# A change to a kernel

A Trainium2 kernel in Tile. Each change is traced through the code before it is run; then its result is given, and at the end why.

## The inputs

From the reference program:

~~~python
D_MODEL = 1024
BATCH = 1
SEQ = 2048
DEPTH = 1
HEAD_DIM = 64
SB_HEADS = 8
SB_WIDTH = SB_HEADS * HEAD_DIM
DIFF_HEADS = 4
DIFF_QK_WIDTH = DIFF_HEADS * 2 * HEAD_DIM
DIFF_V_DIM = 2 * HEAD_DIM
DIFF_WIDTH = DIFF_HEADS * DIFF_V_DIM
BLOCK_Q = 128
NORM_EPS = 1e-6
SPLIT_SIZES = (SB_WIDTH, SB_WIDTH, SB_WIDTH, SB_WIDTH,
               DIFF_QK_WIDTH, DIFF_QK_WIDTH, DIFF_WIDTH, DIFF_WIDTH,
               D_MODEL, D_MODEL)
IN_COLS = sum(SPLIT_SIZES)
kernel_name = "stickbreak_diffattn_gated_hybrid"
_drawn_inputs = setup_inputs
def setup_inputs(seed: int = 0) -> dict:
    key = jax.random.key(seed)
    ks = jax.random.split(key, 14)
    f32 = jnp.float32
    nrm = lambda k, shape, s: jax.random.normal(k, shape, f32) * s
    return {
        "x": nrm(ks[0], (BATCH, SEQ, D_MODEL), 1.0),
        "pre_norm_g": 1.0 + nrm(ks[1], (DEPTH, D_MODEL), 0.02),
        "w_in": nrm(ks[2], (DEPTH, D_MODEL, IN_COLS), D_MODEL ** -0.5),
        "b_gate": nrm(ks[3], (DEPTH, 2 * D_MODEL), 0.02),
        "lambda_q1": nrm(ks[4], (DEPTH, HEAD_DIM), 0.1),
        "lambda_k1": nrm(ks[5], (DEPTH, HEAD_DIM), 0.1),
        "lambda_q2": nrm(ks[6], (DEPTH, HEAD_DIM), 0.1),
        "lambda_k2": nrm(ks[7], (DEPTH, HEAD_DIM), 0.1),
        "subln_g": 1.0 + nrm(ks[8], (DEPTH, DIFF_V_DIM), 0.02),
        "w_o_sb": nrm(ks[9], (DEPTH, SB_WIDTH, D_MODEL), SB_WIDTH ** -0.5),
        "w_o_diff": nrm(ks[10], (DEPTH, DIFF_WIDTH, D_MODEL), DIFF_WIDTH ** -0.5),
        "w_out": nrm(ks[11], (DEPTH, D_MODEL, D_MODEL), D_MODEL ** -0.5),
        "post_norm_g": 1.0 + nrm(ks[12], (DEPTH, D_MODEL), 0.02),
    }
def setup_inputs(seed=0):
    import zlib
    import numpy as np
    out = dict(_drawn_inputs(seed))
    spreads = {}
    factors = {'b_gate': 8.0,
     'lambda_k1': 3.14,
     'lambda_q2': 3.304,
     'subln_g': 4.951,
     'post_norm_g': 4.086}
    for name, (base, spread) in spreads.items():
        noise = np.random.default_rng([zlib.crc32(name.encode()), seed]).standard_normal(out[name].shape)
        drawn = base * np.exp(spread * noise) if base else spread * noise
        out[name] = __import__('jax').numpy.asarray(drawn.astype(out[name].dtype))
    for name, factor in factors.items():
        out[name] = (out[name] * factor).astype(out[name].dtype)
    return out
~~~

## The kernel

This version passes the check below.

~~~python
from contextlib import ExitStack
import concourse.bass as bass
import concourse.tile as tile
from concourse import mybir
from concourse.masks import make_identity
from concourse._compat import with_exitstack
F32 = mybir.dt.float32
F32R = mybir.dt.float32r
BF16 = mybir.dt.bfloat16
I32 = mybir.dt.int32
AF = mybir.ActivationFunctionType
ALU = mybir.AluOpType
AX = mybir.AxisListType
PSUM = bass.MemoryType.PSUM
DRAM = bass.MemoryType.DRAM
P = 128
S = 2048
DM = 1024
NC = DM // P
HALF = 1024
CH = 512
CQ = 256
NPAIR = 4
NDIFF = 4
EPS = 1e-6
LATER = 50
LATER_AV = 200
LEAD = 1
SIDES = ((2, 2, 2, 2, 2, 2, 2, 6), (2, 2, 2, 2, 2, 2, 2, 6))
SCALE = 0.125
LAMBDA_INIT = 0.2
SLOPES = [2.0 ** (-8.0 * (h + 1) / NDIFF) for h in range(NDIFF)]
BIG = 1e30
OFF = dict(sb_q=0, sb_k=512, sb_v=1024, sb_z=1536, df_q=2048, df_k=2560, df_v=3072, df_z=3584, g=4096)
def key_chunks(L):
    out, c = [], 0
    while L - c > 0:
        rest = L - c
        w = min(CH, rest)
        if CH < rest < CH + 256:
            w = rest - 256
        out.append((c, w))
        c += w
    return out
@with_exitstack
def hybrid_layer(ctx: ExitStack, tc: tile.TileContext, x, pre_g, w_in, b_gate, lq1, lk1, lq2, lk2, subln_g, w_o_sb, w_o_df, w_out, post_g, out):
    nc = tc.nc
    x2, out2, w2 = x[0], out[0], w_in[0]
    const = ctx.enter_context(tc.tile_pool(name="const", bufs=1))
    dram = ctx.enter_context(tc.tile_pool(name="dram", bufs=1, space=DRAM))
    hpool = ctx.enter_context(tc.tile_pool(name="hpool", bufs=2))
    small = ctx.enter_context(tc.tile_pool(name="small", bufs=4))
    psS = ctx.enter_context(tc.tile_pool(name="psS", bufs=3, space=PSUM))
    psT = ctx.enter_context(tc.tile_pool(name="psT", bufs=2, space=PSUM))
    psO = ctx.enter_context(tc.tile_pool(name="psO", bufs=1, space=PSUM))
    psP = ctx.enter_context(tc.tile_pool(name="psP", bufs=2, space=PSUM))
    ident = const.tile([P, P], F32, name="ident")
    make_identity(nc, ident)
    identb = const.tile([P, P], BF16, name="identb")
    nc.vector.tensor_copy(identb, ident)
    maskb = const.tile([P, P], BF16, name="maskb")
    nc.gpsimd.memset(maskb, 0.0)
    nc.gpsimd.affine_select(maskb, maskb, pattern=[[-1, P]], compare_op=ALU.is_gt, fill=-BIG, base=0, channel_multiplier=1)
    tc.cur_priority += 1000
    gpre = const.tile([P, NC], F32, name="gpre")
    bg = const.tile([P, 16], F32, name="bg")
    sg08 = const.tile([P, 1], F32, name="sg08")
    with nc.allow_non_contiguous_dma(reason="small vectors"):
        with tc.high_priority():
            nc.sync.dma_start(gpre, pre_g[0].rearrange("(c p) -> p c", p=P))
        nc.sync.dma_start(bg, b_gate[0].rearrange("(c p) -> p c", p=P))
        nc.sync.dma_start(sg08, subln_g[0].rearrange("(p o) -> p o", o=1))
    nc.vector.tensor_scalar_mul(sg08, sg08, 1.0 - LAMBDA_INIT)
    lv = const.tile([P, 4, 64], F32, name="lv")
    for i, a in enumerate((lq1, lk1, lq2, lk2)):
        nc.sync.dma_start(lv[:, i, :], a.to_broadcast((P, 64)))
    ls = const.tile([P, 8], F32, name="ls")
    lscr = const.tile([P, 64], F32, name="lscr")
    for i in range(2):
        nc.vector.tensor_tensor_reduce(lscr, lv[:, 2 * i, :], lv[:, 2 * i + 1, :], scale=1.0, scalar=0.0, op0=ALU.mult, op1=ALU.add, accum_out=ls[:, i:i + 1])
    nc.scalar.activation(ls[:, 2:4], ls[:, 0:2], AF.Sigmoid)
    nc.scalar.activation(ls[:, 4:6], ls[:, 0:2], AF.Sigmoid, scale=-1.0)
    nc.vector.reciprocal(ls[:, 4:6], ls[:, 4:6])
    nc.vector.tensor_mul(ls[:, 2:4], ls[:, 2:4], ls[:, 4:6])
    neglam = const.tile([P, 1], F32, name="neglam")
    nc.vector.tensor_sub(neglam, ls[:, 3:4], ls[:, 2:3])
    nc.vector.tensor_scalar_add(neglam, neglam, -LAMBDA_INIT)
    tc.cur_priority -= 1000
    k_dram = [dram.tile([P, HALF], F32R, name=f"k_dram{i}") for i in range(16)]
    v_dram = [dram.tile([P, 8, P], F32R, name=f"v_dram{i}") for i in range(8)]
    vd_dram = [dram.tile([P, 8, 2 * P], F32R, name=f"vd_dram{i}") for i in range(NDIFF)]
    zb_dram = [dram.tile([P, S], F32, name=f"zb_dram{i}") for i in range(NPAIR)]
    z_dram = [dram.tile([P, S], F32, name=f"z_dram{i}") for i in range(NDIFF)]
    g_dram = [dram.tile([P, S], F32, name=f"g_dram{i}") for i in range(16)]
    uh_dram = [dram.tile([P, S], F32R, name=f"uh_dram{i}") for i in range(8)]
    ul_dram = [dram.tile([P, S], F32R, name=f"ul_dram{i}") for i in range(8)]
    vcarry = const.tile([P, NPAIR], F32, name="vcarry")
    nc.vector.memset(vcarry, 0.0)
    def rsqrt(v, n, name):
        y = small.tile([P, 8], I32, name=f"{name}_y", tag="rs_y")[:, :n]
        t = small.tile([P, 8], F32, name=f"{name}_t", tag="rs_t")[:, :n]
        nc.vector.tensor_scalar(y, v.bitcast(I32), 1, None, ALU.logical_shift_right)
        nc.vector.tensor_scalar(y, y, -1.0, 1597463007.0, ALU.mult, ALU.add)
        yf = y.bitcast(F32)
        for _ in range(3):
            nc.vector.tensor_mul(t, yf, yf)
            nc.vector.scalar_tensor_tensor(t, t, -0.5, v, ALU.mult, ALU.mult)
            nc.vector.scalar_tensor_tensor(yf, t, 1.5, yf, ALU.add, ALU.mult)
        return yf
    class lane:
        def __init__(self, off):
            self.off = off
        def __enter__(self):
            tc.cur_priority = tc.cur_priority + self.off
        def __exit__(self, *e):
            tc.cur_priority = tc.cur_priority - self.off
    def copy(dst, src):
        nc.sync.dma_start(dst.bitcast(F32), src.bitcast(F32))
    def split_w(src, hi, lo, raw):
        nc.sync.dma_start(raw, src)
        nc.gpsimd.tensor_scalar(hi, raw, 1.0, 0.0, ALU.mult, ALU.add)
        nc.vector.tensor_sub(lo, raw, hi.bitcast(F32))
    early_w = {}
    def load_w(col, name):
        if col in early_w:
            return early_w.pop(col)
        hi = wpool.tile([P, 8, P], F32R, name=f"{name}_hi", tag="w_hi")
        lo = wpool.tile([P, 8, P], F32R, name=f"{name}_lo", tag="w_lo")
        src = w2[:, col:col + P].rearrange("(c p) n -> p c n", p=P)
        for k in range(2):
            cs = slice(4 * k, 4 * k + 4)
            split_w(src[:, cs, :], hi[:, cs, :], lo[:, cs, :], wpool.tile([P, 4, P], F32, name=f"{name}_raw{k}", tag="raw"))
        return hi, lo
    def mm3(ps, w, r, cs):
        n, last = 0, 3 * len(cs) - 1
        for c in cs:
            for a, b in ((w[0], r[0]), (w[0], r[1]), (w[1], r[0])):
                nc.tensor.matmul(ps, a[:, c, :], b[:, c, :], start=n == 0, stop=n == last)
                n += 1
    BUFS = {"K": 3, "V": 3, "Q": 8, "row": 4, "Th": 2, "Tl": 2, "vt": 1, "dv": 1, "zs": 3, "u": 2, "o": 1}
    apool = None
    def T(shape, dt, name, tag):
        return apool.tile(shape, dt, name=name, tag=tag, bufs=BUFS[tag])
    hT = {}
    def load_x(hf, gl, tags):
        t0 = hf * HALF + gl * CH
        ss = small.tile([P, 8], F32, name=f"xss_{hf}_{gl}", tag="xss")
        xs = []
        sqs = [T([P, CH], F32, f"xsq_{hf}_{gl}_{m}", ("vt", "dv")[m]) for m in range(2)]
        for r2 in range(2):
            xt = T([P, 2, DM], F32, f"x_{hf}_{gl}_{r2}", tags[r2])
            for k in range(2):
                r = 2 * r2 + k
                nc.sync.dma_start(xt[:, k, :], x2[t0 + r * P:t0 + (r + 1) * P, :])
                for m in range(2):
                    nc.scalar.activation(sqs[m], xt[:, k, m * CH:(m + 1) * CH], AF.Square, accum_out=ss[:, 4 * m + r:4 * m + r + 1])
                xs.append(xt[:, k, :])
        v = small.tile([P, 4], F32, name=f"xv_{hf}_{gl}", tag="xv")
        nc.vector.tensor_add(v, ss[:, 0:4], ss[:, 4:8])
        nc.vector.tensor_scalar(v, v, 1.0 / DM, EPS, ALU.mult, ALU.add)
        rstd = rsqrt(v, 4, f"xr_{hf}_{gl}")
        for r in range(4):
            nc.vector.tensor_scalar_mul(xs[r], xs[r], rstd[:, r:r + 1])
        return xs
    def build_h(hf, gl, xs):
        hh = hpool.tile([P, NC, CH], F32R, name=f"hh_{hf}_{gl}", tag="hh")
        hl = hpool.tile([P, NC, CH], F32R, name=f"hl_{hf}_{gl}", tag="hl")
        for c in range(NC):
            pool, tag = ((psP, "pj"), (psS, "S"))[c % 2]
            ps = pool.tile([P, CH], F32, name=f"hps_{hf}_{gl}_{c}", tag=tag)
            with lane(LATER):
                for r in range(4):
                    nc.tensor.transpose(ps[:, r * P:(r + 1) * P], xs[r][:, c * P:(c + 1) * P], ident)
            nc.scalar.activation(hh[:, c, :], ps, AF.Copy, scale=gpre[:, c:c + 1])
            nc.vector.scalar_tensor_tensor(hl[:, c, :], ps, gpre[:, c:c + 1], hh[:, c, :].bitcast(F32), ALU.mult, ALU.subtract)
        hT[hf, gl] = (hh, hl)
    def proj_ps(w, hf, gl, name):
        ps = psP.tile([P, CH], F32, name=name, tag="pj")
        with lane(LATER):
            mm3(ps, w, hT[hf, gl], range(NC))
        return ps
    def proj_k(st, col, hf, idx, name):
        w = load_w(col, f"{name}_w")
        ka = T([P, S], F32R, f"{name}_a", "K")
        kb = T([P, S], F32R, f"{name}_b", "K")
        st["K"] = ka, kb
        if hf:
            copy(ka[:, :HALF], k_dram[idx])
            copy(kb[:, :HALF], k_dram[idx + 1])
        for gl in range(2):
            ps = proj_ps(w, hf, gl, f"{name}_ps{gl}")
            cs = slice(hf * HALF + gl * CH, hf * HALF + (gl + 1) * CH)
            nc.scalar.activation(ka[0:64, cs], ps[0:64], AF.Copy)
            nc.vector.tensor_sub(ka[64:128, cs], ps[0:64], ka[0:64, cs].bitcast(F32))
            nc.scalar.activation(kb[64:128, cs], ps[64:128], AF.Copy)
            nc.vector.tensor_sub(kb[0:64, cs], ps[64:128], kb[64:128, cs].bitcast(F32))
            yield
        if not hf:
            copy(k_dram[idx], ka[:, :HALF])
            copy(k_dram[idx + 1], kb[:, :HALF])
    def proj_q(st, col, hf, scale, name):
        w = load_w(col, f"{name}_w")
        q = st["Q"] = [[None, None], [None, None]]
        for gl in range(2):
            ps = proj_ps(w, hf, gl, f"{name}_ps{gl}")
            q1s = [T([P, CH], F32R, f"{name}_1_{gl}_{hd}", "Q") for hd in range(2)]
            q2 = T([P, CH], F32R, f"{name}_2_{gl}", "Q")
            for hd in range(2):
                own, other = (slice(0, 64), slice(64, 128)) if hd == 0 else (slice(64, 128), slice(0, 64))
                q1 = q1s[hd]
                nc.scalar.activation(q1[own], ps[own], AF.Copy, scale=scale)
                if scale == 1.0:
                    nc.vector.tensor_sub(q2[own], ps[own], q1[own].bitcast(F32))
                else:
                    nc.vector.scalar_tensor_tensor(q2[own], ps[own], scale, q1[own].bitcast(F32), ALU.mult, ALU.subtract)
                copy(q1[other], q1[own])
                q[hd][gl] = (q1, q2[own])
            yield
    def proj_z(hf, gl, w, name):
        ps = proj_ps(w, hf, gl, name)
        sg = T([P, CH], F32, f"{name}_sg", "dv")
        nc.scalar.activation(sg, ps, AF.Sigmoid)
        zs = T([P, CH], F32, f"{name}_zs", "zs")
        nc.vector.tensor_mul(zs, ps, sg)
        return zs
    def side(hf):
        def z(d):
            w = load_w(OFF["df_z"] + d * P, f"zd{hf}{d}_w")
            for gl in range(2):
                t0 = hf * HALF + gl * CH
                zs = proj_z(hf, gl, w, f"zd{hf}{d}{gl}")
                nc.sync.dma_start(z_dram[d][:, t0:t0 + CH], zs)
                yield
        def g(k):
            w = load_w(OFF["g"] + k * P, f"g{hf}{k}_w")
            for gl in range(2):
                t0 = hf * HALF + gl * CH
                ps = proj_ps(w, hf, gl, f"g{hf}{k}{gl}")
                zs = T([P, CH], F32, f"g{hf}{k}{gl}_s", "zs")
                nc.scalar.activation(zs, ps, AF.Identity, bias=bg[:, k:k + 1])
                nc.sync.dma_start(g_dram[k][:, t0:t0 + CH], zs)
                yield
        return [z(d) for d in range(NDIFF)] + [g(k) for k in range(16)]
    def sb_project(p, hf):
        n = f"s{hf}{p}"
        st = {}
        def v():
            w = load_w(OFF["sb_v"] + p * P, f"{n}v_w")
            V = st["V"] = [T([P, 16, P], F32R, f"{n}v_{hd}", "V") for hd in range(2)]
            if hf:
                for hd in range(2):
                    copy(V[hd][:, 0:8, :], v_dram[2 * p + hd])
            for gl in range(2):
                ps = proj_ps(w, hf, gl, f"{n}v_ps{gl}")
                vt = T([P, CH], F32, f"{n}vt{gl}", "vt")
                nc.scalar.activation(vt, ps, AF.Copy)
                dv = T([P, CH], F32, f"{n}dv{gl}", "dv")
                nc.vector.tensor_sub(dv[:, 0:1], vcarry[:, p:p + 1], vt[:, 0:1])
                nc.vector.tensor_sub(dv[:, 1:], vt[:, 0:CH - 1], vt[:, 1:])
                nc.vector.tensor_copy(vcarry[:, p:p + 1], vt[:, CH - 1:])
                pt = psP.tile([P, 4, P], F32, name=f"{n}vps{gl}", tag="pj")
                with lane(LATER):
                    for b in range(4):
                        nc.tensor.transpose(pt[:, b, :], dv[:, b * P:(b + 1) * P], ident)
                b0 = hf * 8 + gl * 4
                for hd in range(2):
                    hi, lo = (slice(0, 64), slice(64, 128)) if hd == 0 else (slice(64, 128), slice(0, 64))
                    src = pt[:, :, hd * 64:(hd + 1) * 64]
                    nc.scalar.activation(V[hd][:, b0:b0 + 4, hi], src, AF.Copy)
                    nc.vector.tensor_sub(V[hd][:, b0:b0 + 4, lo], src, V[hd][:, b0:b0 + 4, hi].bitcast(F32))
                yield
            if not hf:
                for hd in range(2):
                    copy(v_dram[2 * p + hd], V[hd][:, 0:8, :])
        def z():
            w = load_w(OFF["sb_z"] + p * P, f"{n}z_w")
            for gl in range(2):
                t0 = hf * HALF + gl * CH
                zs = proj_z(hf, gl, w, f"{n}z{gl}")
                nc.sync.dma_start(zb_dram[p][:, t0:t0 + CH], zs)
                yield
        return [proj_q(st, OFF["sb_q"] + p * P, hf, 1.0, f"{n}q"), proj_k(st, OFF["sb_k"] + p * P, hf, 2 * p, f"{n}k"), v(), z()], st
    def store_u(u, idx, t0, name):
        uh = T([P, CH], F32R, f"{name}_uh", "Th")
        ul = T([P, CH], F32R, f"{name}_ul", "Tl")
        nc.scalar.activation(uh, u, AF.Copy)
        nc.vector.tensor_sub(ul, u, uh.bitcast(F32))
        copy(uh_dram[idx][:, t0:t0 + CH], uh)
        copy(ul_dram[idx][:, t0:t0 + CH], ul)
    def load_z(z, t0, name):
        zt = T([P, CH], F32, name, "zs")
        nc.sync.dma_start(zt, z[:, t0:t0 + CH])
        return zt
    def qk(ps, K, q, qs, c0, ww, hd, last=True):
        own = slice(64 * hd, 64 * hd + 64)
        nc.tensor.matmul(ps[:, :ww], q[0][:, qs], K[:, c0:c0 + ww], start=True, stop=False)
        nc.tensor.matmul(ps[:, :ww], q[1][:, qs], K[own, c0:c0 + ww], start=False, stop=last)
    def sb_group(p, hf, hd, gl, K, V, q, u):
        n = f"a{hf}{p}{hd}{gl}"
        G = 2 * hf + gl
        O = psO.tile([P, CH], F32, name=f"{n}_O", tag="O")
        prev = None
        for kc in range(G, -1, -1):
            R = T([P, 4, CH], F32, f"{n}_R{kc}", "row")
            for r in range(4):
                w = P * (r + 1) if kc == G else CH
                ww = max(w, 256)
                qs = slice(r * P, (r + 1) * P)
                ps = psS.tile([P, CH], F32, name=f"{n}_S{kc}{r}", tag="S")
                qk(ps, K, q, qs, kc * CH, ww, hd, kc != G)
                if kc == G:
                    nc.tensor.matmul(ps[:, qs], identb, maskb, start=False, stop=True)
                if r % 2 == 0:
                    bg_ = T([P, 4, CH], F32, f"{n}_b{kc}{r}", "row")
                b, g = bg_[:, 2 * (r % 2), :w], bg_[:, 2 * (r % 2) + 1, :w]
                nc.scalar.activation(b, ps[:, :w], AF.Sigmoid, scale=SCALE)
                nc.scalar.activation(g, ps[:, :w], AF.Sigmoid, scale=-SCALE)
                init = 0.0 if kc == G else prev[:, r, 0:1]
                nc.vector.tensor_tensor_scan(R[:, r, :w][:, ::-1], g[:, ::-1], b[:, ::-1], init, ALU.mult, ALU.subtract)
            prev = R
            for j in range(4):
                r0 = j if kc == G else 0
                pt = psT.tile([P, CH], F32, name=f"{n}_T{kc}{j}", tag="T")
                for r in range(r0, 4):
                    nc.tensor.transpose(pt[:, r * P:(r + 1) * P], R[:, r, j * P:(j + 1) * P], ident)
                hi = T([P, CH], F32R, f"{n}_h{kc}{j}", "Th")
                lo = T([P, CH], F32R, f"{n}_l{kc}{j}", "Tl")
                c0, m0 = r0 * P, min(r0 * P, 256)
                if m0 < c0:
                    nc.gpsimd.memset(hi[:, m0:c0].bitcast(F32), 0.0)
                    nc.gpsimd.memset(lo[:, m0:c0].bitcast(F32), 0.0)
                nc.scalar.activation(hi[:, c0:], pt[:, c0:], AF.Copy)
                nc.vector.tensor_sub(lo[:, c0:], pt[:, c0:], hi[:, c0:].bitcast(F32))
                lhs = V[:, kc * 4 + j, :]
                with lane(LATER_AV):
                    nc.tensor.matmul(O[:, m0:], lhs, hi[:, m0:], start=kc == G and j == 0, stop=False)
                    nc.tensor.matmul(O[:, m0:], lhs, lo[:, m0:], start=False, stop=kc == 0 and j == 3)
            yield 0.7 if kc == G else 1
        own, other = (slice(0, 64), slice(64, 128)) if hd == 0 else (slice(64, 128), slice(0, 64))
        nc.scalar.activation(u[own], O[other], AF.Copy)
        nc.vector.tensor_add(u[own], O[own], u[own])
    def sb_attend(p, hf, st):
        us = [T([P, CH], F32, f"u{hf}{p}{gl}", "u") for gl in range(2)]
        for hd in range(2):
            for gl in range(2):
                yield from sb_group(p, hf, hd, gl, st["K"][hd], st["V"][hd], st["Q"][hd][gl], us[gl])
        for gl in range(2):
            t0 = hf * HALF + gl * CH
            zt = load_z(zb_dram[p], t0, f"uz{hf}{p}{gl}")
            nc.vector.tensor_mul(us[gl], us[gl], zt)
            store_u(us[gl], p, t0, f"us{hf}{p}{gl}")
    def df_project(d, hf):
        n = f"d{hf}{d}"
        st = {}
        def v():
            w = load_w(OFF["df_v"] + d * P, f"{n}v_w")
            V = st["V"] = [None, None]
            if hf:
                V[0] = T([P, 8, 2 * P], F32R, f"{n}V0", "V")
                copy(V[0], vd_dram[d])
            V[hf] = T([P, 8, 2 * P], F32R, f"{n}V1", "V")
            for gl in range(2):
                ps = proj_ps(w, hf, gl, f"{n}v_ps{gl}")
                vt = T([P, CH], F32, f"{n}vt{gl}", "vt")
                nc.scalar.activation(vt, ps, AF.Copy)
                pt = psP.tile([P, 4, P], F32, name=f"{n}vps{gl}", tag="pj")
                with lane(LATER):
                    for b in range(4):
                        nc.tensor.transpose(pt[:, b, :], vt[:, b * P:(b + 1) * P], ident)
                bs = slice(gl * 4, gl * 4 + 4)
                nc.scalar.activation(V[hf][:, bs, 0:P], pt, AF.Copy)
                nc.vector.tensor_sub(V[hf][:, bs, P:2 * P], pt, V[hf][:, bs, 0:P].bitcast(F32))
                yield
            if not hf:
                copy(vd_dram[d], V[0])
        return [proj_q(st, OFF["df_q"] + d * P, hf, SCALE, f"{n}q"), proj_k(st, OFF["df_k"] + d * P, hf, 8 + 2 * d, f"{n}k"), v()], st
    def df_block(d, hf, ii, st, bm, o, ss, l1):
        n = f"f{hf}{d}"
        K, V, Q = st["K"], st["V"], st["Q"]
        i = 8 * hf + ii
        L = P * (i + 1)
        gl, qs = ii // 4, slice((ii % 4) * P, (ii % 4 + 1) * P)
        base = S - P - P * i
        rows = []
        l2 = small.tile([P, 1], F32, name=f"{n}_l2_{ii}", tag="dl2")
        for m in range(2):
            row = T([P, S], F32, f"{n}_row{m}_{ii}", "row")
            mx = small.tile([P, 8], F32, name=f"{n}_mx{m}_{ii}", tag="mx")
            ck = key_chunks(L)
            for ci, (c0, w) in enumerate(ck):
                ps = psS.tile([P, CH], F32, name=f"{n}_S{ii}{m}{ci}", tag="S")
                qk(ps, K[m], Q[m][gl], qs, c0, max(w, 256), m)
                nc.vector.tensor_tensor_reduce(row[:, c0:c0 + w], ps[:, :w], bm[:, base + c0:base + c0 + w], scale=1.0, scalar=-3e38, op0=ALU.add, op1=ALU.max, accum_out=mx[:, ci:ci + 1])
            nc.vector.tensor_reduce(mx[:, 7:8], mx[:, :len(ck)], axis=AX.X, op=ALU.max, negate=True)
            nc.scalar.activation(row[:, :L], row[:, :L], AF.Exp, bias=mx[:, 7:8], accum_out=l1[:, ii:ii + 1] if m == 0 else l2)
            rows.append(row)
        nc.vector.reciprocal(l2, l2)
        nc.vector.scalar_tensor_tensor(l2, l1[:, ii:ii + 1], l2, neglam, ALU.mult, ALU.mult)
        nc.vector.scalar_tensor_tensor(rows[0][:, :L], rows[1][:, :L], l2, rows[0][:, :L], ALU.mult, ALU.add)
        O = psO.tile([P, CH], F32, name=f"{n}_O{ii}", tag="O")
        for j0 in range(0, i + 1, 4):
            nb = min(4, i + 1 - j0)
            pt = psT.tile([P, CH], F32, name=f"{n}_T{ii}{j0}", tag="T")
            for b in range(nb):
                nc.tensor.transpose(pt[:, b * P:(b + 1) * P], rows[0][:, (j0 + b) * P:(j0 + b + 1) * P], ident)
            hi = T([P, CH], F32R, f"{n}_h{ii}{j0}", "Th")
            lo = T([P, CH], F32R, f"{n}_l{ii}{j0}", "Tl")
            nc.scalar.activation(hi[:, :nb * P], pt[:, :nb * P], AF.Copy)
            nc.vector.tensor_sub(lo[:, :nb * P], pt[:, :nb * P], hi[:, :nb * P].bitcast(F32))
            for b in range(nb):
                j = j0 + b
                rhs = V[j // 8][:, j % 8, :]
                nc.tensor.matmul(O[:, :2 * P], hi[:, b * P:(b + 1) * P], rhs, start=j == 0, stop=False)
                nc.tensor.matmul(O[:, :2 * P], lo[:, b * P:(b + 1) * P], rhs, start=False, stop=j == i)
        oo = o[:, ii % 4, :]
        nc.scalar.activation(oo, O[:, P:2 * P], AF.Copy)
        nc.vector.tensor_add(oo, O[:, 0:P], oo)
        sq = T([P, P], F32, f"{n}_sq{ii}", "vt")
        nc.vector.tensor_tensor_reduce(sq, oo, oo, scale=1.0, scalar=0.0, op0=ALU.mult, op1=ALU.add, accum_out=ss[:, ii:ii + 1])
    def df_attend(d, hf, st):
        n = f"f{hf}{d}"
        bm = T([P, S], F32, f"{n}_bm", "row")
        bi = bm.bitcast(I32)
        nc.gpsimd.iota(bi, pattern=[[1, S]], base=P - S, channel_multiplier=-1)
        nc.gpsimd.tensor_scalar(bm, bi, SLOPES[d], 0.0, ALU.mult, ALU.add)
        nc.gpsimd.affine_select(bm, bm, pattern=[[-1, S]], compare_op=ALU.is_ge, fill=-BIG, base=S - P, channel_multiplier=1)
        ss = small.tile([P, 8], F32, name=f"{n}_ss", tag="dss")
        l1 = small.tile([P, 8], F32, name=f"{n}_l1", tag="dl1")
        for gl in range(2):
            o = T([P, 4, P], F32, f"{n}_o{gl}", "o")
            for ii in range(4 * gl, 4 * gl + 4):
                df_block(d, hf, ii, st, bm, o, ss, l1)
                yield 8 * hf + ii + 1
            t0 = hf * HALF + gl * CH
            g4 = slice(4 * gl, 4 * gl + 4)
            v = small.tile([P, 4], F32, name=f"{n}_v{gl}", tag="dv_")
            nc.vector.tensor_mul(v, l1[:, g4], l1[:, g4])
            nc.vector.tensor_scalar_mul(v, v, EPS)
            nc.vector.scalar_tensor_tensor(v, ss[:, g4], 1.0 / P, v, ALU.mult, ALU.add)
            rstd = rsqrt(v, 4, f"{n}_r{gl}")
            pt = psT.tile([P, CH], F32, name=f"{n}_UT{gl}", tag="T")
            for b in range(4):
                nc.vector.tensor_scalar_mul(o[:, b, :], o[:, b, :], rstd[:, b:b + 1])
                nc.tensor.transpose(pt[:, b * P:(b + 1) * P], o[:, b, :], ident)
            u = T([P, CH], F32, f"{n}_u{gl}", "u")
            zt = load_z(z_dram[d], t0, f"{n}_z{gl}")
            nc.vector.scalar_tensor_tensor(u, pt, sg08, zt, ALU.mult, ALU.mult)
            store_u(u, 4 + d, t0, f"{n}us{gl}")
    def load_wo():
        tiles = []
        for m in range(2):
            lo = hpool.tile([P, NC, CH], F32R, name=f"wol{m}", tag="hl")
            hi = hpool.tile([P, NC, CH], F32R, name=f"woh{m}", tag="hh")
            cs = slice(m * CH, (m + 1) * CH)
            for c in range(NC):
                src = (w_o_sb, w_o_df)[c // 4][0][(c % 4) * P:(c % 4 + 1) * P, cs]
                split_w(src, hi[:, c, :], lo[:, c, :], T([P, CH], F32, f"wo_raw{m}{c}", "Q"))
            tiles.append((hi, lo))
        return tiles
    def load_wout():
        out_ = []
        for m in range(2):
            parts = [[], []]
            for k in range(2):
                tag = (("K", "V"), ("row", "row"))[m][k]
                lo = T([P, 4, CH], F32R, f"wtl{m}{k}", tag)
                hi = T([P, 4, CH], F32R, f"wth{m}{k}", tag)
                for c in range(4):
                    r = (4 * k + c) * P
                    split_w(w_out[0][r:r + P, m * CH:(m + 1) * CH], hi[:, c, :], lo[:, c, :], T([P, CH], F32, f"wt_raw{m}{k}{c}", "Q"))
                parts[0].append(hi)
                parts[1].append(lo)
            out_.append(parts)
        return out_
    def load_u(q):
        t0 = q * CQ
        uh = T([P, NC, CQ], F32R, f"uh{q}", "K")
        ul = T([P, NC, CQ], F32R, f"ul{q}", "V")
        for e in range(8):
            copy(uh[:, e, :], uh_dram[e][:, t0:t0 + CQ])
            copy(ul[:, e, :], ul_dram[e][:, t0:t0 + CQ])
        return uh, ul
    def merge(q, wo):
        U = load_u(q)
        t0 = q * CQ
        if q % 2:
            mh, ml = ([T([P, 2, CQ], F32R, f"m{q}{part}{k}", "Q") for k in range(4)] for part in range(2))
        else:
            mh, ml = ([wpool.tile([P, 4, CQ], F32R, name=f"m{q}{part}{k}", tag=("w_hi", "w_lo")[part]) for k in range(2)] for part in range(2))
        mh, ml = ([t[:, c, :] for t in ts_ for c in range(t.shape[1])] for ts_ in (mh, ml))
        for db in range(8):
            n = f"y{q}{db}"
            w = [t[:, :, (db % 4) * P:(db % 4 + 1) * P] for t in wo[db // 4]]
            ps = psP.tile([P, 2, CQ], F32, name=n, tag="pj")
            gt = T([P, 2, CQ], F32, f"{n}g", "zs")
            for br in range(2):
                nc.sync.dma_start(gt[:, br, :], g_dram[8 * br + db][:, t0:t0 + CQ])
                with lane(LATER):
                    mm3(ps[:, br, :], w, U, range(4 * br, 4 * br + 4))
            nc.scalar.activation(gt, gt, AF.Sigmoid)
            nc.vector.tensor_mul(gt, ps, gt)
            nc.gpsimd.tensor_add(gt[:, 0, :], gt[:, 0, :], gt[:, 1, :])
            nc.scalar.activation(mh[db], gt[:, 0, :], AF.Copy)
            nc.vector.tensor_sub(ml[db], gt[:, 0, :], mh[db].bitcast(F32))
        return mh, ml
    def finish(q, M, wt, pgb):
        t0 = q * CQ
        for tb in range(CQ // P):
            rs = slice(t0 + tb * P, t0 + (tb + 1) * P)
            ss = small.tile([P, 2], F32, name=f"oss{q}{tb}", tag="oss")
            xrs, ors = [], []
            for m in range(2):
                cs = slice(m * CH, (m + 1) * CH)
                xr = T([P, CH], F32, f"xr{q}{tb}{m}", "Th")
                nc.sync.dma_start(xr, x2[rs, cs])
                ps = psS.tile([P, CH], F32, name=f"o{q}{tb}{m}", tag="S")
                i = 0
                for c in range(NC):
                    for a, b in ((0, 0), (0, 1), (1, 0)):
                        nc.tensor.matmul(ps, M[a][c][:, tb * P:(tb + 1) * P], wt[m][b][c // 4][:, c % 4, :], start=i == 0, stop=i == 3 * NC - 1)
                        i += 1
                sq = T([P, CH], F32, f"osq{q}{tb}{m}", "vt")
                orow = T([P, CH], F32, f"or{q}{tb}{m}", "Tl")
                nc.scalar.activation(sq, ps, AF.Square, accum_out=ss[:, m:m + 1])
                nc.scalar.activation(orow, ps, AF.Copy)
                xrs.append(xr)
                ors.append(orow)
            v = small.tile([P, 1], F32, name=f"ov{q}{tb}", tag="ov")
            nc.vector.tensor_add(v, ss[:, 0:1], ss[:, 1:2])
            nc.vector.tensor_scalar(v, v, 1.0 / DM, EPS, ALU.mult, ALU.add)
            rstd = rsqrt(v, 1, f"orr{q}{tb}")
            for m in range(2):
                nc.vector.scalar_tensor_tensor(ors[m], ors[m], rstd, pgb[m], ALU.mult, ALU.mult)
                nc.gpsimd.tensor_add(xrs[m], xrs[m], ors[m])
                nc.sync.dma_start(out2[rs, m * CH:(m + 1) * CH], xrs[m])
    with tc.tile_pool(name="wpool", bufs=2, reuse_waits="tile") as wpool, tc.tile_pool(name="att", bufs=1, reuse_waits="tile") as apool:
        xs = [load_x(0, gl, ("V", "VK"[gl])) for gl in range(2)]
        for c in (OFF["sb_q"], OFF["sb_k"]):
            early_w[c] = load_w(c, f"first_w{c}")
        build_h(0, 0, xs[0])
        heads = [(hf, sb, i) for hf in range(2) for sb in (1, 0) for i in range(4)]
        project = lambda hf, sb, i: (sb_project if sb else df_project)(i, hf)
        def run(steps):
            for f in steps:
                for _ in f:
                    pass
        def by_chunk(a, b):
            for _ in range(2):
                for f in (a, b):
                    next(f)
                    yield
            for f in (a, b):
                next(f, None)
        steps, st = project(*heads[0])
        both = by_chunk(*steps[:2])
        next(both), next(both)
        build_h(0, 1, xs[1])
        run([both, *steps[2:]])
        sides = side(0)
        for k, (hf, sb, i) in enumerate(heads):
            nxt = heads[k + 1] if k + 1 < len(heads) else None
            turn = nxt and nxt[0] != hf
            fill = [sides.pop(0) for _ in range(SIDES[hf][k % 8])]
            after, st2 = [], None
            if nxt and not turn:
                steps, st2 = project(*nxt)
                fill += steps if sb else steps[:1]
                after = [] if sb else steps[1:]
            total = 8 * hf + 4.8 if sb else sum(range(8 * hf + 1, 8 * hf + 9))
            n_fill, done, at = 2 * len(fill), 0, 0.0
            if turn or not nxt:
                fill[-2:] = [by_chunk(*fill[-2:])]
            if turn:
                x0 = load_x(1, 0, "VV")
            def stream():
                for f in fill:
                    yield from f
            fs = stream()
            for w in (sb_attend if sb else df_attend)(i, hf, st):
                at += w
                while done < n_fill and done < LEAD + n_fill * at / total:
                    done += 1
                    next(fs, None)
            for _ in fs:
                pass
            run(after)
            if turn:
                assert not sides
                build_h(1, 0, x0)
                steps, st2 = project(*nxt)
                both = by_chunk(*steps[:2])
                next(both), next(both)
                build_h(1, 1, load_x(1, 1, "KV"))
                run([both, *steps[2:]])
                sides = side(1)
            st = st2
        assert not sides
        wo = load_wo()
        M = merge(0, wo)
        wt = load_wout()
        pgb = [T([P, CH], F32, f"pgb{m}", "u") for m in range(2)]
        for m in range(2):
            nc.sync.dma_start(pgb[m], post_g[:, m * CH:(m + 1) * CH].to_broadcast((P, CH)))
        for q in range(S // CQ):
            M2 = merge(q + 1, wo) if q + 1 < S // CQ else None
            finish(q, M, wt, pgb)
            M = M2
_INS = ["x", "pre_norm_g", "w_in", "b_gate", "lambda_q1", "lambda_k1", "lambda_q2", "lambda_k2", "subln_g", "w_o_sb", "w_o_diff", "w_out", "post_norm_g"]
_OUTS = [((1, 2048, 1024), "float32")]
def kernel(**inputs):
    import numpy as _np
    import concourse.bacc as _bacc
    import concourse.tile as _tile
    from concourse import mybir as _mybir
    from concourse.bass_utils import run_bass_kernel_spmd as _run
    nc = _bacc.Bacc("TRN2", target_bir_lowering=False, num_devices=1)
    arrays, args = {}, []
    for name in _INS:
        a = _np.ascontiguousarray(inputs[name])
        arrays[f"in_{name}_dram"] = a
        args.append(nc.dram_tensor(f"in_{name}_dram", a.shape, _mybir.dt.from_np(a.dtype), kind="ExternalInput").ap())
    for i, (shape, dtype) in enumerate(_OUTS):
        dt = _mybir.dt.from_np(_np.dtype(dtype))
        args.append(nc.dram_tensor(f"out_{i}_dram", shape, dt, kind="ExternalOutput").ap())
    with _tile.TileContext(nc, schedule_with_timeline_sim=True) as tc:
        hybrid_layer(tc, *args)
    r = _run(nc, [arrays], core_ids=[0])
    got = tuple(r.results[0][f"out_{i}_dram"] for i in range(len(_OUTS)))
    return got[0]
~~~

## The check

Each version is built for the chip and then run in the instruction-level simulator with its race detector on. The run must end, and the outputs must be finite and agree with the reference within bounds. A version can fail by a data race, a semaphore race, a deadlock, NaN or inf, wrong values, a read of memory that it has not written, or a refusal by the build. The simulator fills memory that was never written with NaN and refuses most reads of bytes that still belong to an earlier tile. Tile gives a tile its slot at its first write; tiles of one tag take their slots in the order in which the code first writes them, while other ready work may be reordered; a deadlock over slots is found when the kernel is built. The race detector takes semaphore waits and drains, with what follows from them, as order. Queue order serves between TensorE's matmuls and transposes, except in the row-tile case below; on another engine it does not order a compute instruction's write after an earlier compute instruction's read, whatever the distance. It also counts as data races, when nothing orders them, two engines on one PSUM bank and 32-partition quadrant, reads included; two matmuls from different row tiles of one tiling mode into one bank and quadrant; and two Pool instructions in which different Q7 cores both read or both write the same 16 partitions, the cores being counted from each operand's start partition. A wait on an engine's compute instruction covers its earlier compute instructions. Most reads of SBUF or PSUM bytes last written under another tensor's name are refused, padding included.

## Change 1, to the kernel above

~~~diff
--- before.py
+++ after.py
@@ -7,6 +7,7 @@
 F32 = mybir.dt.float32
 F32R = mybir.dt.float32r
 BF16 = mybir.dt.bfloat16
+F16 = mybir.dt.float16
 I32 = mybir.dt.int32
 AF = mybir.ActivationFunctionType
 ALU = mybir.AluOpType
@@ -61,6 +62,8 @@
     maskb = const.tile([P, P], BF16, name="maskb")
     nc.gpsimd.memset(maskb, 0.0)
     nc.gpsimd.affine_select(maskb, maskb, pattern=[[-1, P]], compare_op=ALU.is_gt, fill=-BIG, base=0, channel_multiplier=1)
+    ones = const.tile([P, 1], F32, name="ones")
+    nc.vector.memset(ones, 1.0)
     tc.cur_priority += 1000
     gpre = const.tile([P, NC], F32, name="gpre")
     bg = const.tile([P, 16], F32, name="bg")
@@ -137,7 +140,7 @@
             for a, b in ((w[0], r[0]), (w[0], r[1]), (w[1], r[0])):
                 nc.tensor.matmul(ps, a[:, c, :], b[:, c, :], start=n == 0, stop=n == last)
                 n += 1
-    BUFS = {"K": 3, "V": 3, "Q": 8, "row": 4, "Th": 2, "Tl": 2, "vt": 1, "dv": 1, "zs": 3, "u": 2, "o": 1}
+    BUFS = {"K": 3, "V": 3, "Q": 7, "row": 4, "Th": 2, "Tl": 2, "vt": 1, "dv": 1, "zs": 2, "u": 2, "bm": 1, "bd": 1}
     apool = None
     def T(shape, dt, name, tag):
         return apool.tile(shape, dt, name=name, tag=tag, bufs=BUFS[tag])
@@ -295,6 +298,9 @@
         own = slice(64 * hd, 64 * hd + 64)
         nc.tensor.matmul(ps[:, :ww], q[0][:, qs], K[:, c0:c0 + ww], start=True, stop=False)
         nc.tensor.matmul(ps[:, :ww], q[1][:, qs], K[own, c0:c0 + ww], start=False, stop=last)
+    def qk_part(part, ps, K, q, qs, c0, ww, hd, last):
+        own = slice(64 * hd, 64 * hd + 64) if part else slice(0, P)
+        nc.tensor.matmul(ps[:, :ww], q[part][:, qs], K[own, c0:c0 + ww], start=part == 0, stop=last)
     def sb_group(p, hf, hd, gl, K, V, q, u):
         n = f"a{hf}{p}{hd}{gl}"
         G = 2 * hf + gl
@@ -374,77 +380,107 @@
             if not hf:
                 copy(vd_dram[d], V[0])
         return [proj_q(st, OFF["df_q"] + d * P, hf, SCALE, f"{n}q"), proj_k(st, OFF["df_k"] + d * P, hf, 8 + 2 * d, f"{n}k"), v()], st
-    def df_block(d, hf, ii, st, bm, o, ss, l1):
+    def df_row(d, hf, ii, st, bias, l1):
         n = f"f{hf}{d}"
-        K, V, Q = st["K"], st["V"], st["Q"]
+        K, Q = st["K"], st["Q"]
+        bm, bd = bias
         i = 8 * hf + ii
         L = P * (i + 1)
         gl, qs = ii // 4, slice((ii % 4) * P, (ii % 4 + 1) * P)
-        base = S - P - P * i
-        rows = []
         l2 = small.tile([P, 1], F32, name=f"{n}_l2_{ii}", tag="dl2")
+        rows = [T([P, S], F32, f"{n}_row{m}_{ii}", "row") for m in range(2)]
+        mxs = [small.tile([P, 8], F32, name=f"{n}_mx{m}_{ii}", tag="mx") for m in range(2)]
+        ck = key_chunks(L)
+        for ci, (c0, w) in enumerate(ck):
+            pss = [psS.tile([P, CH], F32, name=f"{n}_S{ii}{m}{ci}", tag="S") for m in range(2)]
+            for part in range(2):
+                for m in range(2):
+                    qk_part(part, pss[m], K[m], Q[m][gl], qs, c0, max(w, 256), m, part == 1)
+            for m in range(2):
+                b0 = S - P - P * i + c0
+                own = P if ci == len(ck) - 1 else 0
+                pieces = [(0, w - own, bm[:, b0:b0 + w - own], ci)] if w > own else []
+                if own:
+                    pieces.append((w - P, P, bd, 6))
+                for p0, pw, bias_, col in pieces:
+                    nc.vector.tensor_tensor_reduce(rows[m][:, c0 + p0:c0 + p0 + pw], pss[m][:, p0:p0 + pw], bias_, scale=1.0, scalar=-3e38, op0=ALU.add, op1=ALU.max, accum_out=mxs[m][:, col:col + 1])
+        n_mx = len(ck) - (ck[-1][1] == P)
         for m in range(2):
-            row = T([P, S], F32, f"{n}_row{m}_{ii}", "row")
-            mx = small.tile([P, 8], F32, name=f"{n}_mx{m}_{ii}", tag="mx")
-            ck = key_chunks(L)
-            for ci, (c0, w) in enumerate(ck):
-                ps = psS.tile([P, CH], F32, name=f"{n}_S{ii}{m}{ci}", tag="S")
-                qk(ps, K[m], Q[m][gl], qs, c0, max(w, 256), m)
-                nc.vector.tensor_tensor_reduce(row[:, c0:c0 + w], ps[:, :w], bm[:, base + c0:base + c0 + w], scale=1.0, scalar=-3e38, op0=ALU.add, op1=ALU.max, accum_out=mx[:, ci:ci + 1])
-            nc.vector.tensor_reduce(mx[:, 7:8], mx[:, :len(ck)], axis=AX.X, op=ALU.max, negate=True)
-            nc.scalar.activation(row[:, :L], row[:, :L], AF.Exp, bias=mx[:, 7:8], accum_out=l1[:, ii:ii + 1] if m == 0 else l2)
-            rows.append(row)
+            mx = mxs[m]
+            if n_mx:
+                nc.vector.tensor_reduce(mx[:, 5:6], mx[:, :n_mx], axis=AX.X, op=ALU.max)
+                nc.vector.tensor_scalar(mx[:, 7:8], mx[:, 5:6], mx[:, 6:7], -1.0, ALU.max, ALU.mult)
+            else:
+                nc.vector.tensor_scalar(mx[:, 7:8], mx[:, 6:7], -1.0, None, ALU.mult)
+            nc.scalar.activation(rows[m][:, :L], rows[m][:, :L], AF.Exp, bias=mx[:, 7:8], accum_out=l1[:, ii:ii + 1] if m == 0 else l2)
         nc.vector.reciprocal(l2, l2)
         nc.vector.scalar_tensor_tensor(l2, l1[:, ii:ii + 1], l2, neglam, ALU.mult, ALU.mult)
         nc.vector.scalar_tensor_tensor(rows[0][:, :L], rows[1][:, :L], l2, rows[0][:, :L], ALU.mult, ALU.add)
-        O = psO.tile([P, CH], F32, name=f"{n}_O{ii}", tag="O")
-        for j0 in range(0, i + 1, 4):
-            nb = min(4, i + 1 - j0)
+        return rows[0]
+    def df_pair(d, hf, ii, st, rows, O):
+        n = f"f{hf}{d}"
+        V = st["V"]
+        i = 8 * hf + ii
+        for j0 in range(0, i, 2):
             pt = psT.tile([P, CH], F32, name=f"{n}_T{ii}{j0}", tag="T")
-            for b in range(nb):
-                nc.tensor.transpose(pt[:, b * P:(b + 1) * P], rows[0][:, (j0 + b) * P:(j0 + b + 1) * P], ident)
+            edge = j0 + 1 == i
+            for jj in range(2):
+                for b in range(2):
+                    if not (edge and jj == 1 and b == 0):
+                        nc.tensor.transpose(pt[:, (2 * jj + b) * P:(2 * jj + b + 1) * P], rows[b][:, (j0 + jj) * P:(j0 + jj + 1) * P], ident)
             hi = T([P, CH], F32R, f"{n}_h{ii}{j0}", "Th")
             lo = T([P, CH], F32R, f"{n}_l{ii}{j0}", "Tl")
-            nc.scalar.activation(hi[:, :nb * P], pt[:, :nb * P], AF.Copy)
-            nc.vector.tensor_sub(lo[:, :nb * P], pt[:, :nb * P], hi[:, :nb * P].bitcast(F32))
-            for b in range(nb):
-                j = j0 + b
-                rhs = V[j // 8][:, j % 8, :]
-                nc.tensor.matmul(O[:, :2 * P], hi[:, b * P:(b + 1) * P], rhs, start=j == 0, stop=False)
-                nc.tensor.matmul(O[:, :2 * P], lo[:, b * P:(b + 1) * P], rhs, start=False, stop=j == i)
-        oo = o[:, ii % 4, :]
-        nc.scalar.activation(oo, O[:, P:2 * P], AF.Copy)
-        nc.vector.tensor_add(oo, O[:, 0:P], oo)
-        sq = T([P, P], F32, f"{n}_sq{ii}", "vt")
-        nc.vector.tensor_tensor_reduce(sq, oo, oo, scale=1.0, scalar=0.0, op0=ALU.mult, op1=ALU.add, accum_out=ss[:, ii:ii + 1])
+            if edge:
+                nc.gpsimd.memset(hi[:, 2 * P:3 * P].bitcast(F32), 0.0)
+                nc.gpsimd.memset(lo[:, 2 * P:3 * P].bitcast(F32), 0.0)
+            for cs in (slice(0, 2 * P), slice(3 * P, 4 * P)) if edge else (slice(0, CH),):
+                nc.scalar.activation(hi[:, cs], pt[:, cs], AF.Copy)
+                nc.vector.tensor_sub(lo[:, cs], pt[:, cs], hi[:, cs].bitcast(F32))
+            for jj in range(2):
+                j = j0 + jj
+                vh, vl = (V[j // 8][:, j % 8, e * P:(e + 1) * P] for e in range(2))
+                ms = slice(2 * jj * P, 2 * (jj + 1) * P)
+                for e, (a, r) in enumerate(((vh, hi), (vh, lo), (vl, hi))):
+                    nc.tensor.matmul(O, a, r[:, ms], start=j == 0 and e == 0, stop=j == i and e == 2)
     def df_attend(d, hf, st):
         n = f"f{hf}{d}"
-        bm = T([P, S], F32, f"{n}_bm", "row")
-        bi = bm.bitcast(I32)
-        nc.gpsimd.iota(bi, pattern=[[1, S]], base=P - S, channel_multiplier=-1)
-        nc.gpsimd.tensor_scalar(bm, bi, SLOPES[d], 0.0, ALU.mult, ALU.add)
-        nc.gpsimd.affine_select(bm, bm, pattern=[[-1, S]], compare_op=ALU.is_ge, fill=-BIG, base=S - P, channel_multiplier=1)
-        ss = small.tile([P, 8], F32, name=f"{n}_ss", tag="dss")
+        bm = T([P, S], F16, f"{n}_bm", "bm")
+        bd = T([P, P], F32, f"{n}_bd", "bd")
+        bi = T([P, S], F32, f"{n}_bi", "row")
+        nc.gpsimd.iota(bi.bitcast(I32), pattern=[[1, S]], base=P - S, channel_multiplier=-1)
+        nc.gpsimd.tensor_scalar(bm, bi.bitcast(I32), SLOPES[d], 0.0, ALU.mult, ALU.add)
+        nc.gpsimd.tensor_scalar(bd, bi[:, S - P:].bitcast(I32), SLOPES[d], 0.0, ALU.mult, ALU.add)
+        nc.gpsimd.affine_select(bd, bd, pattern=[[-1, P]], compare_op=ALU.is_ge, fill=-BIG, base=0, channel_multiplier=1)
         l1 = small.tile([P, 8], F32, name=f"{n}_l1", tag="dl1")
         for gl in range(2):
-            o = T([P, 4, P], F32, f"{n}_o{gl}", "o")
+            t0 = hf * HALF + gl * CH
+            O = psO.tile([P, CH], F32, name=f"{n}_O{gl}", tag="O")
+            rows = []
             for ii in range(4 * gl, 4 * gl + 4):
-                df_block(d, hf, ii, st, bm, o, ss, l1)
+                rows.append(df_row(d, hf, ii, st, (bm, bd), l1))
+                if ii % 2:
+                    df_pair(d, hf, ii, st, rows, O[:, (ii % 4 - 1) * P:(ii % 4 + 1) * P])
+                    rows = []
                 yield 8 * hf + ii + 1
-            t0 = hf * HALF + gl * CH
-            g4 = slice(4 * gl, 4 * gl + 4)
+            zt = load_z(z_dram[d], t0, f"{n}_z{gl}")
+            sq = T([P, CH], F32, f"{n}_sq{gl}", "vt")
+            u = T([P, CH], F32, f"{n}_u{gl}", "u")
+            nc.scalar.activation(sq, O, AF.Square)
+            nc.vector.scalar_tensor_tensor(u, O, sg08, zt, ALU.mult, ALU.mult)
+            pq = psT.tile([P, CH], F32, name=f"{n}_UQ{gl}", tag="T")
+            for b in range(4):
+                nc.tensor.matmul(pq[:, b:b + 1], sq[:, b * P:(b + 1) * P], ones, start=True, stop=True)
             v = small.tile([P, 4], F32, name=f"{n}_v{gl}", tag="dv_")
-            nc.vector.tensor_mul(v, l1[:, g4], l1[:, g4])
+            nc.vector.tensor_mul(v, l1[:, 4 * gl:4 * gl + 4], l1[:, 4 * gl:4 * gl + 4])
             nc.vector.tensor_scalar_mul(v, v, EPS)
-            nc.vector.scalar_tensor_tensor(v, ss[:, g4], 1.0 / P, v, ALU.mult, ALU.add)
+            nc.vector.scalar_tensor_tensor(v, pq[:, 0:4], 1.0 / P, v, ALU.mult, ALU.add)
             rstd = rsqrt(v, 4, f"{n}_r{gl}")
+            rb = T([P, 4, P], F32, f"{n}_rb{gl}", "dv")
+            nc.vector.tensor_copy(rb, rstd.unsqueeze(2).to_broadcast([P, 4, P]))
             pt = psT.tile([P, CH], F32, name=f"{n}_UT{gl}", tag="T")
             for b in range(4):
-                nc.vector.tensor_scalar_mul(o[:, b, :], o[:, b, :], rstd[:, b:b + 1])
-                nc.tensor.transpose(pt[:, b * P:(b + 1) * P], o[:, b, :], ident)
-            u = T([P, CH], F32, f"{n}_u{gl}", "u")
-            zt = load_z(z_dram[d], t0, f"{n}_z{gl}")
-            nc.vector.scalar_tensor_tensor(u, pt, sg08, zt, ALU.mult, ALU.mult)
+                nc.tensor.transpose(pt[:, b * P:(b + 1) * P], rb[:, b, :], ident)
+            nc.vector.tensor_mul(u, u, pt)
             store_u(u, 4 + d, t0, f"{n}us{gl}")
     def load_wo():
         tiles = []
@@ -484,7 +520,8 @@
         U = load_u(q)
         t0 = q * CQ
         if q % 2:
-            mh, ml = ([T([P, 2, CQ], F32R, f"m{q}{part}{k}", "Q") for k in range(4)] for part in range(2))
+            mh = [T([P, 2, CQ], F32R, f"mh{q}{k}", "Q") for k in range(4)]
+            ml = [T([P, 2, CQ], F32R, f"ml{q}{k}", "Q") for k in range(2)] + [T([P, 4, CQ], F32R, f"ml{q}2", "bm")]
         else:
             mh, ml = ([wpool.tile([P, 4, CQ], F32R, name=f"m{q}{part}{k}", tag=("w_hi", "w_lo")[part]) for k in range(2)] for part in range(2))
         mh, ml = ([t[:, c, :] for t in ts_ for c in range(t.shape[1])] for ts_ in (mh, ml))
~~~

### Trace

1. The diff, in order.
- `F16` is a new dtype name.
- `ones` is a [P,1] F32 tile in `const`, with a Vector memset.
- `BUFS`: Q goes 8→7 and zs 3→2, `o` is gone, `bm` and `bd` are new with one slot each.
- `qk_part` is one half of `qk`.
- `df_row` holds scores, maxima and exp. It uses two psS tiles per chunk, mx columns 0..3, 5, 6, 7, and two row slots.
- `df_pair` transposes and multiplies for two query blocks. It uses psT, Th, Tl and 256 columns of O.
- `df_attend` has an F16 bias, an F32 diagonal bias, O held over four blocks, a norm by matmul with `ones`, and rstd through `rb` (dv) and a transpose.
- `merge` for odd q uses 6 Q tiles and one `bm` tile.

2. Space. Q loses 2048 B, zs 2048 B and `o` 2048 B. `bm` is 2048 × 2 = 4096 B, `bd` is 512 B, and `ones` is a few bytes. The `dss` tag also goes. The total shrinks. PSUM stays 3+2+1+2 = 8 banks.

3. Bias values. Are they exact in F16? iota gives `-1920 + col - p`, from -2047 to 127. SLOPES are 2^-2, 2^-4, 2^-6 and 2^-8. An integer below 2048 needs 11 bits, and a power of two only shifts it; the smallest nonzero value is 2^-8. It is exact. The fill of -1e30 does not fit F16, but it goes only into `bd`, which is F32. `bd` reads `bi[:, S - P:]`, values col' - p, and keeps p - col' ≥ 0, which is the old mask. `bi` is written by iota under its own name before both Pool reads.

4. Bias slices. For i=0: L=128, chunk (0,128), own=128, so the only piece is (0,128,bd,6). For i=4: L=640, chunks (0,384),(384,256). The first piece reads bm[1408:1792]; the second reads bm[1792:1920] and then bd at p0=128, so row columns 512..639. That is the diagonal block. For i=15: chunks of 512; the last is c0=1536, piece (0,384) reads bm[1536:1920], and bd covers 1920..2047. Every element of `rows[m][:, :L]` is written.

5. Maxima. Does the reduce read an unwritten column? A last chunk of width 128 occurs only for L=128, because a rest of 640 is cut 384+256. Then `n_mx` is 0 and the else branch reads only column 6. Otherwise columns 0..n_mx-1 are all written, at most 0..3. Columns 5, 6 and 7 are separate. `tensor_scalar` takes pointer scalar mx[:,6:7] and immediate -1.0, both legal. The result is minus the overall maximum.

6. `qk_part`. Order: full matmul m0, full m1, then rows 0..63 into bank A and rows 64..127 into bank B. Do two row tiles meet in one bank? `pss[0]` and `pss[1]` are separate tiles, each padded to a bank, so no. Within one bank the sequence is full array, then 64 rows, with start on the first and stop on the second, as `qk` issues it. Operands are `q[1]` = q2[own] and K[own], on equal partitions. psS has three slots and a chunk needs two. For L=128, K[:, 0:256] is read, and K has 1024 written columns.

7. `df_pair`, first trip ii=1, i=1: j0=0 and edge holds. Transposes fill pt slots 0,1,3. Slot 2 (key block 1 for query block 0) is skipped, and row 0 is indeed not written there. The copies read 0..255 and 384..511 only, and the memsets write 256..383 of hi and lo. All 512 columns are written before the matmul. Middle trip i=7, j0=2: four transposes, full copy. Last i=15, j0=14: edge again. Output is [v dim, 256 queries] with lhsT = V block and rhs = P^T, correct in orientation. The dropped lo·lo term is second order in the rounding error.

8. O flags. Pair 0 writes columns 0..255, pair 1 columns 256..511 of one bank. The Trainium skill's PSUM page says a first-flag matmul clears written bits over the whole bank, not data. Is pair 0 closed by then? Its last matmul has j==i, e==2. Pair 1 comes after it in code and TensorE completes matmuls in program order. Could the scheduler put pair 1's start earlier? Both pairs write one bank of the one tile `O`, and there Tile gives two TensorE instructions queue order, in the order of the code. `merge` opens its second group in one bank in the same manner, `ps[:, br, :]`. This risk is small.

9. Row slots, four. bi, A0, A1, B0 fill them; B1 waits for bi, whose readers are two Pool instructions. C0 and C1 need releases from A1, B1 or A0, and all their readers, `df_pair` included, precede in code. No cycle.

10. Does O held for four blocks, with zs at 2 and Q at 7, close a loop? O of gl=1 waits for readers of O of gl=0: the Square (vt) and u (needs zt in zs). zt waits for earlier zs tiles of side jobs, which need psP. psP could be held by a new proj_q waiting for Q slots, which wait for gl=1 rows. Count for hf=0: n_fill=6, total 36. After ii=0 done=2, after ii=3 done=3, after ii=4 done=4, after ii=5 done=5. The q steps are 5 and 6, so they follow the gl=0 tail in code. For hf=1 (total 100): 2,3,3,4,5,6, so q starts after ii=4, again after the tail. The side jobs feeding earlier zs tiles are steps 1..4, ahead of the q ps tiles. No loop.

11. Q at 7 in sb. Old head holds 6, one is free. New q gl0 takes the free one, then those released after groups (0,0) and (0,1); q gl1 needs releases of the hd=1 groups. Do these groups need psP, zs, vt or dv? `sb_group` uses psO, psS, psT, row, Th, Tl only; `load_z` comes after all groups. Q therefore drains without the stuck projections. Closed. At the turn, projection follows attention, and the first head needs 6 of 7.

12. Tail of df_attend. Square on ACT and the product on DVE both read O's bank; Tile serializes two engines on one bank of a tensor. `pq[:, b:b+1]` = sq block^T @ ones, both F32, gives per-query sums; four starts in one bank clear bits only, and no group accumulates further. v = EPS·l1² + ss/128, as before. `rb[q, b, :]` = rstd[q,b]; its transpose gives rstd[q] on every v partition. u = O·sg08·z·rstd, with sg08 on v partitions. The vt and dv slots are taken sq then rb with no projection emitted between, and rb's writer waits on pq, which no later tile holds. psT has two slots for pq and pt.

13. `merge`, odd q. mh is 4×2 = 8 blocks; ml is 2×2 + 4 = 8. Q live 6 of 7, with the previous odd set already consumed by `finish` in code. The `bm` tile is 4×256×4 = 4096 B, equal to the slot. The generator on the next line evaluates `(mh, ml)` before rebinding.

14. Weighing. No certain fault stands. The riskiest new access is the second start in O's bank, closed by `stop=j == i and e == 2` with TensorE's order. The next is the slot chain of step 10, closed by the fill counts. Left over is whether `unsqueeze` with `to_broadcast`, or an F16 operand beside F32 PSUM in the reduce, is accepted; the printed lines give no reason against either. The forecast is a pass.

Verdict before the run: it passes the check (chance of passing: 85 in 100).

### Result

The version passed the check.

## Why change 1 passed

A near version deadlocked:

~~~text
DeadlockException: Deadlock detected!
Tile y20g_19760 (needed by I-19761, InstDMACopy from kernel.py::533) is waiting for a slot of tag 'zs' of pool 'att' (bufs=2); all of that tag's slots are held by y16g_19502, y17g_19535.
Tile m113_19302 (needed by I-19533, InstTensorTensor from kernel.py::540) is waiting for a slot of tag 'Q' of pool 'att' (bufs=7); all of that tag's slots are held by m100_19295, m101_19296, m102_19297, m103_19298, m110_19299, m111_19300, m112_19301.
Tile uh3_20193 (needed by I-20195, InstDMACopy from kernel.py::121) is waiting for a slot of tag 'K' of pool 'att' (bufs=3); all of that tag's slots are held by uh2_19737, wth00_19202, wtl00_19201.
[cut]
~~~

From that version to this one:

~~~diff
--- before.py
+++ after.py
@@ -521,5 +521,6 @@
         t0 = q * CQ
         if q % 2:
-            mh, ml = ([T([P, 2, CQ], F32R, f"m{q}{part}{k}", "Q") for k in range(4)] for part in range(2))
+            mh = [T([P, 2, CQ], F32R, f"mh{q}{k}", "Q") for k in range(4)]
+            ml = [T([P, 2, CQ], F32R, f"ml{q}{k}", "Q") for k in range(2)] + [T([P, 4, CQ], F32R, f"ml{q}2", "bm")]
         else:
             mh, ml = ([wpool.tile([P, 4, CQ], F32R, name=f"m{q}{part}{k}", tag=("w_hi", "w_lo")[part]) for k in range(2)] for part in range(2))
~~~

The easiest place to break was `merge` for odd q. In `for q in range(S // CQ)`, `merge(q + 1, wo)` is written before `finish(q, M, wt, pgb)`, and every tile of the merged block stays live until its own `finish` reads it. The near version asks for 2 × 4 = 8 tiles of tag Q, with `"Q": 7`. Its message shows this: m100 to m103 and m110 to m112 hold all seven slots, and m113, blocks 6 and 7 of `ml`, waits. A slot comes free only after `finish(1)`, which also reads m113. That closes a cycle. I-19533, the tensor_tensor that needs m113, is likely the `tensor_sub` into `ml[6]` for y16; y16g and y17g then keep both zs slots, so y20g waits, and the K wait follows likely in the same way.

This version takes 4 + 2 = 6 Q tiles. `[T([P, 4, CQ], F32R, f"ml{q}2", "bm")]` carries blocks 4 to 7 in 4 × 256 × 4 = 4096 B, exactly the slot of the F16 `bm`, whose attention users are over. The next odd merge follows the previous odd `finish` in code, so one `bm` slot is enough. The starting kernel kept all eight in Q with `"Q": 8`. The rule comes from the message and the check's slot order.

The trace in hindsight. The forecast was right. Step 13 decided it: "Q live 6 of 7, with the previous odd set already consumed by `finish` in code", and 4096 B equals the `bm` slot. It did not say that eight tiles against seven slots would close a cycle, and step 14 ranked the second start in O's bank above this place. Step 10 counts only the heads with n_fill = 6; the head with six side jobs has n_fill = 12 and no q projection, so its conclusion was left uncounted there. One detail of step 11 is false: `sb_group` does not use only psO, psS, psT, row, Th and Tl, since its last two lines also write `u`, whose slot is given at that first write. The build found no loop through that tag, so the step's conclusion stands. The result settles step 14's doubts in the build and simulator: `unsqueeze` with `to_broadcast`, and an F16 operand beside F32 PSUM, are accepted. It also settles step 8's question about pair 1's start for the simulator; a chip run is not run.

To carry over. When a change cuts a tag's slots, recount the tiles of that tag in every later phase that reuses it, here the odd `merge`, whose tiles all live until a `finish` written later. Moving some to another tag needs room for its slots, which are sized to the largest tile of the tag, and a slot there whose earlier users, if any, end without waiting for the moved tiles.
